# A change to a kernel

A Trainium2 kernel in Tile. Each change is traced through the code before it is run; then its result is given, and at the end why.

## The inputs

From the reference program:

~~~python
D_MODEL = 1024
BATCH = 1
SEQ = 256
DEPTH = 1
CHUNK = 64
Q_BLOCK = 128
ATT_WIDTH = D_MODEL // 2
ATT_HEAD_DIM = 64
ATT_HEADS = ATT_WIDTH // (2 * ATT_HEAD_DIM)
LRU_WIDTH = D_MODEL - ATT_WIDTH
LRU_BLOCKS = 8
LRU_BLOCK_DIM = LRU_WIDTH // LRU_BLOCKS
LRU_C = 8.0
CONV_WIDTH = 4
IN_COLS = 3 * ATT_WIDTH + 2 * LRU_WIDTH
N_EXPERTS = 32
TOP_K = 4
D_EXPERT = D_MODEL
SWIGLU_LIMIT = 7.0
SWIGLU_ALPHA = 1.702
EXPERT_BLOCK = 256
ALPHA = (2.0 * DEPTH) ** 0.25
BETA = (8.0 * DEPTH) ** -0.25
LN_EPS = 1e-5
SUBLN_EPS = 1e-5
kernel_name = "hybrid_diffattn_rglru_moe_deepnorm"
~~~

The reference program's inputs, by name, type and shape:

~~~text
x: float32 [1, 256, 1024]
ln0_g: float32 [1024]
ln0_b: float32 [1024]
w_in: float32 [1, 1024, 2560]
conv_w: float32 [1, 4, 512]
conv_b: float32 [1, 512]
w_rg_a: float32 [1, 8, 64, 64]
b_rg_a: float32 [1, 8, 64]
w_rg_x: float32 [1, 8, 64, 64]
b_rg_x: float32 [1, 8, 64]
lru_lambda: float32 [1, 512]
lam_q1: float32 [1, 64]
lam_k1: float32 [1, 64]
lam_q2: float32 [1, 64]
lam_k2: float32 [1, 64]
subln_g: float32 [1, 128]
w_out: float32 [1, 1024, 1024]
ln1_g: float32 [1, 1024]
ln1_b: float32 [1, 1024]
w_router: float32 [1, 1024, 32]
b_router: float32 [1, 32]
w_gu: float32 [1, 32, 1024, 2048]
b_gu: float32 [1, 32, 2048]
w_down: float32 [1, 32, 1024, 1024]
b_down: float32 [1, 32, 1024]
ln2_g: float32 [1, 1024]
ln2_b: float32 [1, 1024]
~~~

## The kernel

This version passes the check below. Parts that the changes do not touch are left out, as marked.

~~~python
import math
from contextlib import ExitStack
import concourse.bass as bass
import concourse.tile as tile
from concourse import mybir
from concourse._compat import with_exitstack
from concourse.masks import make_identity
F32 = mybir.dt.float32
F32R = mybir.dt.float32r
I32 = mybir.dt.int32
AF = mybir.ActivationFunctionType
OP = mybir.AluOpType
AX = mybir.AxisListType
ENG = mybir.EngineType
P = 128
D = 1024
T = 256
NT = T // P
KT = D // P
H = 4
NE = 32
CAP = 64
OCAP = 32
NX = 15
FIXED = 4
WIDE = 12
ALPHA = 2.0 ** 0.25
EPS = 1e-5
LAM_INIT = 0.8 - 0.6 * math.exp(-0.0)
BIG = 1e30
BIGGEST = 3.4028234663852886e38
NW1 = 6
LATE = 21
NPRE = 4
SLOTS = (0, 0, 0, 0, 2, 1, 0, 4, 0, 5)
NH = 6
NU = 4
FIN = (10, 12)
WARM = 9
SB = 4
LOP = ((0, 2, 3), (1, 3), (1, 3), (0, 1, 3), (0, 1, 2, 3), (0, 2), (1,))
RING = 1024
TKW = dict(schedule_with_timeline_sim=True)
GROUPS = [[e, e + 1] for e in range(0, NE, 2)]
@with_exitstack
def trunk(ctx, tc, x, ln0_g, ln0_b, w_in, conv_w, conv_b, w_rg_a, b_rg_a, w_rg_x, b_rg_x,
          lru_lambda, lam_q1, lam_k1, lam_q2, lam_k2, subln_g, w_out, ln1_g, ln1_b,
          w_router, b_router, w_gu, b_gu, w_down, b_down, ln2_g, ln2_b, out):
    nc = tc.nc
    ctx.enter_context(tc.manual_schedule(engines={ENG.PE, ENG.SP}))
    V, A, PE, G, SP = nc.vector, nc.scalar, nc.tensor, nc.gpsimd, nc.sync
    PSUM = bass.MemoryType.PSUM
    keep = ctx.enter_context(tc.tile_pool(name="keep", bufs=1))
    wpool = ctx.enter_context(tc.tile_pool(name="wpool", bufs=NW1, reuse_waits="tile"))
    sb, sa, sr = ExitStack(), ExitStack(), ExitStack()
    pb = sb.enter_context(tc.tile_pool(name="pb", bufs=1, side="right"))
    pr = sr.enter_context(tc.tile_pool(name="pr", bufs=1, side="right"))
    pa = sa.enter_context(tc.tile_pool(name="pa", bufs=1))
    s1p, s2p = ExitStack(), ExitStack()
    psp = s1p.enter_context(tc.tile_pool(name="psp", bufs=4, space=PSUM, side="right"))
    pss = s2p.enter_context(tc.tile_pool(name="pss", bufs=2, space=PSUM))
    wpool2 = []
    def f32(ap):
        return ap.bitcast(F32)
    def ps1(name):
        return psp.tile([P, 512], F32, tag="ps", name=name)
    def ps2(name):
        return pss.tile([P, 2, 512], F32, tag="sc", name=name)
    acc = [keep.tile([P, D], F32, name=f"acc{t}") for t in range(NT)]
    def kunit(t, name, shape=(P, D)):
        return keep.tile(list(shape), F32, tag=f"K{t}", name=name)
    def unit(tag, name, shape=(P, 4, T), dtype=F32):
        return pa.tile(list(shape), dtype, tag=tag, name=name)
    def wtile(name, pool=0):
        return (wpool, *wpool2)[pool].tile([P, 4096], F32, tag=f"w{pool}", name=name)
    def load_in(c, parts=1, between=()):
        src = w_in[0][:, c * 512:(c + 1) * 512].rearrange("(j p) n -> p j n", p=P)
        ws = []
        ww = wtile(f"win{c}").rearrange("p (h j n) -> p h j n", h=2, j=4)
        for h in range(2):
            w = ww[:, h]
            n = 4 // parts
            for i in range(0, 4, n):
                SP.dma_start(w[:, i:i + n], src[:, 4 * h + i:4 * h + i + n])
            ws.append(w)
            for dst, src_s in between if h == 0 else ():
                SP.dma_start(dst, src_s)
        return ws
    def load_out(c):
        ws = []
        ww = wtile(f"wout{c}").rearrange("p (h j n) -> p h j n", h=2, j=2)
        for h in range(2):
            w = ww[:, h]
            o = c * 512 + h * 256
            SP.dma_start(w, w_out[0][o:o + 256, :].rearrange("(j p) n -> p j n", p=P))
            ws.append(w)
        return ws
    def in_pair(c, jp):
        return win[c][jp // 2][:, 2 * (jp % 2):2 * (jp % 2) + 2]
    tmps = [pa.tile([P, 2, T], F32, tag="s", bufs=SB, name=f"xn{k2}") for k2 in range(SB)]
    wg = unit("W", "wg", (P, 2, 4, P))
    kT = unit("U1", "kT")
    qT = unit("U3", "qT")
    xo = unit("xo", "xo", (P, KT, T), F32R)
    lnb = [unit("A", "g0b", (P, D)), unit("B", "b0b", (P, D))]
    xc = unit("U4", "xc")
    xl = unit("U2", "xl", (P, 4, T + 3))
    distm = pa.tile([P, 384], F32, name="distm")
    lamt = pa.tile([1, 6, 64], F32, tag="s", bufs=SB, name="lamt")
    lamr, lam2 = lamt[:, 0:4], lamt[:, 4:6]
    rows_d = pa.tile([16, P], F32, tag="rows", name="rows_d")
    rows_c = pa.tile([32, P], F32, tag="rows", name="rows_c")
    rows_1 = keep.tile([16, P], F32, name="rows_1")
    row_s = pa.tile([1, P], F32, name="row_s")
    xf = x.rearrange("b (t p) d -> p (b t) d", p=P)
    xt = [kunit(t, f"x{t}") for t in range(NT)]
    for t in range(NT):
        for n in range(2):
            SP.dma_start(xt[t][:, n * 512:(n + 1) * 512], xf[:, t, n * 512:(n + 1) * 512])
    for i, r in enumerate((ln0_g, ln0_b)):
        SP.dma_start(rows_d[8 * i:8 * i + 8, :], r.rearrange("(k c) -> k c", c=P))
    win, wout = {}, {}
    win[0] = load_in(0, 2)
    lams4 = [(lamr[:, i, :], l) for i, l in enumerate((lam_q1, lam_k1, lam_q2, lam_k2))]
    win[1] = load_in(1)
    for dst, src in ((rows_c[0:16, :], conv_w[0].rearrange("w (b c) -> (w b) c", c=P)),
                     (rows_c[16:20, :], conv_b.rearrange("o (b c) -> (o b) c", c=P)),
                     (rows_c[20:24, :], b_rg_a[0].rearrange("(b two) d -> b (two d)", two=2)),
                     (rows_c[24:28, :], b_rg_x[0].rearrange("(b two) d -> b (two d)", two=2)),
                     (rows_c[28:32, :], lru_lambda.rearrange("o (b c) -> (o b) c", c=P))):
        SP.dma_start(dst, src)
    G.memset(wg, 0.0)
    wgs = [(wg[g * 64:(g + 1) * 64, i, :, g * 64:(g + 1) * 64],
            w[0].rearrange("(b two) c d -> two c b d", two=2)[g])
           for i, w in enumerate((w_rg_a, w_rg_x)) for g in range(2)]
    win[3] = load_in(3, between=lams4 + wgs)
    for i, r in enumerate((ln1_g, ln1_b)):
        SP.dma_start(rows_1[8 * i:8 * i + 8, :], r[0].rearrange("(k c) -> k c", c=P))
    SP.dma_start(row_s, subln_g)
    win[2] = load_in(2)
    win[4] = load_in(4)
    wout[0] = load_out(0)
    wr = pb.tile([P, KT, NE], F32, name="wr")
    SP.dma_start(wr.rearrange("p (d j) e -> p d (j e)", j=2), w_router[0].rearrange("(d p j) e -> p d (j e)", p=P, j=2))
    br = pb.tile([1, NE], F32, name="br")
    SP.dma_start(br, b_router)
    bgu = pa.tile([P, 2, 512], F32, tag="atto", name="bgu")
    bgs = [keep.tile([P, 512], F32R, name=f"bgu{i}") for i in range(2)]
    for b in range(2):
        for i in range(4):
            q = 2 * (i % 2) + b
            SP.dma_start(bgu[i * 32:(i + 1) * 32, b], b_gu[0][:, q * 512:(q + 1) * 512])
    wout[1] = load_out(1)
    nchunk = [0]
    W = {}
# ... lines 156 to 158 left out
    def by_register(ex):
        return (w_gu[0][bass.ds(ex, 1)].rearrange("o (d p j) n -> p (o d) (j n)", p=P, j=2),
                w_down[0][bass.ds(ex, 1)].rearrange("o (g b p j) n -> p (o g) b (j n)", g=2, p=P, j=2))
    rows = {}
    def rows_of(e):
        if e not in rows:
            if e < FIXED:
                rows[e] = (w_gu[0, e].rearrange("(d p j) n -> p d (j n)", p=P, j=2),
                           w_down[0, e].rearrange("(g b p j) n -> p g b (j n)", g=2, p=P, j=2))
            else:
                rows[e] = by_register(nc.values_load(who[0][0:1, e:e + 1], engines=[ENG.SP], min_val=0, max_val=NE - 1))
        return rows[e]
    who = []
    def load_chunk():
# ... lines 173 to 177 left out
        if h < NU:
            SP.dma_start(w, gu[:, h])
            for j in range(2):
                W[e, 2 * h + j] = w[:, j * 2 * D:(j + 1) * 2 * D]
            return
        for g in range(2):
            s = down[:, g, h - NU]
            c = KT + 2 * (h - NU) + g
            W[e, c] = w[:, g * 2 * D:(g + 1) * 2 * D]
            for q in (slice(0, D), slice(D, 2 * D)) if (i, g) == (len(seq) - 1, 1) else (slice(0, 2 * D),):
                SP.dma_start(W[e, c][:, q], s[:, q])
    def w_dn(e, m, j, c0, n):
        return W[e, KT + m % 2 * 2 + m // 2][:, j * D + c0:j * D + c0 + n]
    for _ in range(NPRE):
        load_chunk()
    ident = keep.tile([P, P], F32, name="ident")
    make_identity(nc, ident)
    warm = keep.tile([P, 1], F32, name="warm")
    eps_t = keep.tile([P, 1], F32, name="eps_t")
    V.memset(eps_t, EPS)
    zero_t = keep.tile([P, 1], F32, name="zero_t")
    V.memset(zero_t, 0.0)
    A.activation(warm, eps_t, AF.Sqrt)
    ones = keep.tile([P, P], F32, name="ones")
    G.memset(ones, 1.0)
# ... lines 203 to 206 left out
    before = pb.tile([P, P], F32, name="before")
# ... lines 208 to 210 left out
    iota2 = keep.tile([P, 2, CAP], F32, name="iota2")
# ... lines 212 to 214 left out
    def ln_var(st, name, pool):
        mv = pool.tile([P, 2], F32, tag="mv", bufs=2, name=f"mv_{name}")
        V.bn_aggr(mv, st)
        rs = pool.tile([P, 1], F32, tag="rs", bufs=2, name=f"rs_{name}")
        sq[name] = A.activation(rs, mv[:, 1:2], AF.Sqrt, bias=eps_t, scale=1.0)
        return mv, rs
    def ln_finish(st, name, pool):
        mv, rs = ln_var(st, name, pool)
        V.reciprocal(rs, rs)
        return mv, rs
    def split(hi, src, lo, eng=None, act=True):
        if act:
            A.activation(hi, src, AF.Copy)
        else:
            V.tensor_copy(hi, src)
        return (eng or V).tensor_sub(lo, src, f32(hi))
    def bcast_row(ps, rows, j, start=True, stop=True):
        PE.matmul(ps, ident[:16, j:j + 1].to_broadcast([16, P]), rows, start=start, stop=stop, skip_group_check=True)
    def pairs(ap):
        return ap.rearrange("p (d q j) -> p d j q", q=P, j=2)
    def small_transpose(dst, src, ps, rows):
        PE.matmul(ps[:, :rows], src, ident[:rows, :rows], start=True, stop=True)
        V.tensor_copy(dst, ps[:, :rows])
    def pieces(name):
        return [pr.tile([P, 1024], F32R, tag=tag, bufs=n, name=f"{tag}{name}") for tag, n in (("hi", 4), ("lo", 3))]
    halves = {}
    def f32hi(c, jp):
        halves[c, jp] = [t.rearrange("p (j n) -> p j n", j=2) for t in pieces(f"{c}_{jp}")]
        return halves[c, jp][0]
    def split_lo(c, jp):
        hi, lo = halves[c, jp]
        (G if jp in LOP[c] else V).tensor_sub(lo, in_pair(c, jp), f32(hi))
    def split_in(c):
        last = None
        for jp in range(4):
            hi, lo = [t.rearrange("p (j n) -> p j n", j=2) for t in pieces(f"{c}_{jp}")]
            i = split(hi, in_pair(c, jp), lo, G if jp in LOP[c] else V)
            halves[c, jp] = hi, lo
            if jp not in LOP[c]:
                last = i
        return last
    def split_out(c):
        for j in range(4):
            if (c, j) == (1, 3):
                hi = pr.tile([P, 1024], F32R, tag="hi", bufs=4, name="hio1_3")
                lo = keep.tile([P, D], F32R, tag="K1", name="loo1_3")
            else:
                hi, lo = pieces(f"o{c}_{j}")
            split(hi, wout[c][j // 2][:, j % 2], lo, G if j in LOP[5 + c] else V)
            halves[5 + c, j] = hi, lo
    lps = [ps2(f"lnb{i}") for i in range(2)]
    wps = [lps[1][:, i] for i in range(2)]
    def busy(n, ps=None):
        for i in range(n):
            PE.matmul(wps[0][:, :P] if ps is None else ps, ident, ident, start=True, stop=True)
    busy(WARM)
    gb = pa.tile([P, 2, KT], F32, name="gb")
    hold = pr.tile([P, 1024], F32R, tag="hi", bufs=4, name="hold")
    V.memset(f32(hold[:, 0:1]), 0.0)
    xh = pr.tile([P, KT, T], F32R, tag="xh", name="xh")
    pst = [psp.tile([P, 2, T], F32, tag="ps", name=f"xT{k2}") for k2 in range(4)]
    st0 = [pa.tile([P, 2, 6], F32, tag="st", bufs=2, name=f"st0_{t}") for t in range(NT)]
    def stats(t, h):
        V.bn_stats(st0[t][:, h], xt[t][:, h * 512:(h + 1) * 512])
    def rows_n(t, mv, rs):
        V.tensor_scalar(xt[t], xt[t], mv[:, 0:1], rs, op0=OP.subtract, op1=OP.mult)
        for k in range(KT):
            PE.transpose(pst[k // 2][:, k % 2, t * P:(t + 1) * P], xt[t][:, k * P:(k + 1) * P], ident)
    def lnb_rows(i, ks):
        for k in ks:
            bcast_row(lps[i][:, k // 4, k % 4 * P:(k % 4 + 1) * P], rows_d, i * KT + k, k % 4 == 0)
    def scaled(k2):
        tmp = tmps[k2]
        for j in range(2):
            k = 2 * k2 + j
            if k2 % 2 == 0:
                A.activation(tmp[:, j], pst[k2][:, j], AF.Identity, bias=gb[:, 1, k:k + 1], scale=gb[:, 0, k:k + 1])
            else:
                V.tensor_scalar(tmp[:, j], pst[k2][:, j], gb[:, 0, k:k + 1], gb[:, 1, k:k + 1],
                                op0=OP.mult, op1=OP.add)
        if k2 % 2 == 0:
            A.activation(xh[:, 2 * k2:2 * k2 + 2], tmp, AF.Copy)
        else:
            V.tensor_copy(xh[:, 2 * k2:2 * k2 + 2], tmp)
    def rest(k2):
        sl = slice(2 * k2, 2 * k2 + 2)
        return V.tensor_sub(xo[:, sl], tmps[k2], f32(xh[:, sl]))
    with tc.manual_schedule(engines={ENG.DVE, ENG.Activation}):
        stats(0, 0)
        stats(0, 1)
        mv0, rs0 = ln_var(st0[0], "ln0_0", pa)
        stats(1, 0)
        V.reciprocal(rs0, rs0)
        rows_n(0, mv0, rs0)
        stats(1, 1)
        mv1, rs1 = ln_var(st0[1], "ln0_1", pa)
        PE.matmul(wps[1][:, :16], rows_d, ident[:16, :16], start=True, stop=True)
        lnb_rows(0, range(4))
        A.activation(gb.rearrange("p r k -> p (r k)"), wps[1][:, :16], AF.Copy)
        A.activation(f32hi(0, 0), in_pair(0, 0), AF.Copy)
        V.reciprocal(rs1, rs1)
        rows_n(1, mv1, rs1)
        lnb_rows(0, range(4, 8))
        lnb_rows(1, range(8))
        split_lo(0, 0)
        A.activation(f32hi(0, 1), in_pair(0, 1), AF.Copy)
        scaled(1)
        scaled(0)
        rest(0)
        split_lo(0, 1)
        rest(1)
        A.activation(f32hi(0, 2), in_pair(0, 2), AF.Copy)
        split_lo(0, 2)
        scaled(3)
        scaled(2)
        rest(2)
        ln_xo = rest(3)
        ln_hi = A.activation(f32hi(0, 3), in_pair(0, 3), AF.Copy)
        split_lo(0, 3)
    def passes(c, jp, j, k, m):
        hi, lo = halves[c, jp]
        ms = slice(m * P, (m + 1) * P)
        return (hi[:, j, ms], xh[:, k]), (hi[:, j, ms], xo[:, k]), (lo[:, j, ms], xh[:, k])
    def proj(c, ps, ks, ms=(0, 1, 2, 3)):
        for k in ks:
            for m in ms:
                for i, (a, b) in enumerate(passes(c, k // 2, k % 2, k, m)):
                    PE.matmul(ps[m // 2][:, m % 2], a, b, start=k == 0 and m % 2 == 0 and i == 0,
                              stop=k == KT - 1 and i == 2, skip_group_check=True)
    def pj(c):
        return [psp.tile([P, 2, T], F32, tag="ps", name=f"pj{c}_{h}") for h in range(2)]
    with tc.issue_after(ln_hi.ins):
        for i in range(2):
            A.activation(lnb[i].rearrange("p (a b) -> p a b", a=2), lps[i], AF.Copy)
    ps = pj(0)
    proj(0, ps, range(KT))
    for h in range(2):
        A.activation(qT[:, 2 * h:2 * h + 2], ps[h], AF.Copy, scale=0.125)
    lo1 = split_in(1)
    ps = pj(1)
    proj(1, ps, range(KT))
    for h in range(2):
        A.activation(kT[:, 2 * h:2 * h + 2], ps[h], AF.Copy)
    with tc.issue_after(lo1.ins):
        for t in range(NT):
            for n in range(2):
                ns = slice(n * 512, (n + 1) * 512)
                V.tensor_mul(acc[t][:, ns], xt[t][:, ns], lnb[0][:, ns])
                V.tensor_add(acc[t][:, ns], acc[t][:, ns], lnb[1][:, ns])
    lams = pa.tile([1, 2], F32, name="lams")
    lam1 = pa.tile([1, 1], F32, name="lam1")
    lam = pa.tile([P, 1], F32, name="lam")
    with tc.issue_after(ln_xo.ins):
        V.tensor_mul(lam2, lamr[:, 0::2, :], lamr[:, 1::2, :])
    V.tensor_reduce(lams, lam2, axis=AX.X, op=OP.add)
    A.activation(lams, lams, AF.Exp)
    V.tensor_sub(lam1, lams[:, 0:1], lams[:, 1:2])
    V.tensor_scalar(lam1, lam1, LAM_INIT, None, op0=OP.add)
    ps = ps2("ps_lam")[:, 0]
    PE.matmul(ps[:, 0:1], ones[0:1, :], lam1, start=True, stop=True)
    V.tensor_copy(lam, ps[:, 0:1])
# ... lines 376 to 380 left out
    def scores(h):
        sc = ps2(f"sc{h}")
        for qt in range(NT):
            for m in range(2):
# ... lines 385 to 387 left out
        s = pa.tile([P, 2, 384], F32, tag="s", bufs=SB, name=f"s{h}")
        sm[h] = s
        V.scalar_tensor_tensor(s, distm[:, None, :].to_broadcast([P, 2, 384]), -(2.0 ** (-8.0 * (h + 1) / H)),
                               sc[:, :, :384], op0=OP.mult, op1=OP.add)
        mx = pa.tile([P, 2, 2], F32, tag="mx", bufs=2, name=f"mx{h}")
        zs = pa.tile([P, 2, 2], F32, tag="zs", bufs=2, name=f"zs{h}")
# ... lines 394 to 406 left out
    V.memset(xl[:, :, 0:3], 0.0)
    xps = pj(3)
    proj(3, xps, range(0, 1))
    scores(0)
    scores(1)
    proj(3, xps, range(1, 3))
    pc = pa.tile([P, 8, 4], F32, name="pc")
    small_transpose(pc.rearrange("p r b -> p (r b)"), rows_c, ps1("pc_ps"), 32)
    scores(2)
    proj(3, xps, range(3, 5))
    scores(3)
    proj(3, xps, range(5, 8))
    for h in range(2):
        A.activation(xl[:, 2 * h:2 * h + 2, 3:], xps[h], AF.Copy)
    split_in(2)
    for b in range(4):
# ... lines 423 to 426 left out
    csp = pa.tile([P, 4], F32, name="csp")
    e1 = pa.tile([P, 4], F32, name="e1")
    s1 = pa.tile([P, 4], F32, name="s1")
    z1 = pa.tile([P, 4], F32, name="z1")
    h1 = pa.tile([P, 4], F32, name="h1")
    ncsp = pa.tile([P, 4], F32, name="ncsp")
    V.scalar_tensor_tensor(e1, pc[:, 7], -1.0, pc[:, 7], op0=OP.mult, op1=OP.max)
    A.activation(e1, e1, AF.Exp, scale=-1.0)
# ... lines 435 to 449 left out
    vps = [ps1(f"v{t}") for t in range(NT)]
    def values(ks):
        for k in ks:
            hi, lo = halves[2, k // 2]
            for t in range(NT):
                ts = slice(t * P, (t + 1) * P)
                for i, (a, b) in enumerate(((xh[:, k, ts], hi[:, k % 2]), (xo[:, k, ts], hi[:, k % 2]),
                                            (xh[:, k, ts], lo[:, k % 2]))):
                    PE.matmul(vps[t], a, b, start=k == 0 and i == 0, stop=k == KT - 1 and i == 2)
    def weights_t(h):
        ps = ps1(f"aT{h}")
        for i in range(3):
            PE.transpose(ps[:, i * P:(i + 1) * P], sm[h][:, 0, i * P:(i + 1) * P], ident)
        A.activation(sm[h][:, 1], ps[:, :384], AF.Copy)
    r_t = unit("A", "r_t")
    i_t = unit("B", "i_t")
# ... lines 466 to 472 left out
    for which, dst, bi in ((0, r_t, 5), (1, i_t, 6)):
        for h in range(2):
            ps = psp.tile([P, 2, T], F32, tag="ps", name=f"gate{which}_{h}")
            for m in range(2):
                PE.matmul(ps[:, m], wg[:, which, 2 * h + m], xc[:, 2 * h + m], start=True, stop=True)
            for m in range(2):
                b = 2 * h + m
                with tc.issue_after(sm["exp"].ins):
                    sig = A.activation(dst[:, b], ps[:, m], AF.Sigmoid, bias=pc[:, bi, b:b + 1])
        values((6 + which,))
# ... lines 483 to 487 left out
    V.tensor_mul(i_t, i_t, xc)
    with tc.issue_after(sig.ins):
        for b in range(4):
            A.activation(th[:, b], r_t[:, b], AF.Tanh, scale=ncsp[:, b:b + 1])
# ... lines 492 to 494 left out
    V.scalar_tensor_tensor(th, a2, 1.0, th, op0=OP.add, op1=OP.mult)
    with tc.issue_after(v_out.ins):
        for b in range(2):
            V.tensor_copy(bgs[b], bgu[:, b])
            V.tensor_sub(bgs[b][64:128, :], bgu[64:128, b], f32(bgs[b][64:128, :]))
    two = keep.tile([P, 64], F32, name="two")
    G.tensor_add(two, ident[:, 0:64], ident[:, 64:128])
    gps = pj(4)
    proj(4, gps, range(0, 2))
    gsub = pa.tile([P, 1], F32, name="gsub")
    gb1 = keep.tile([P, 2, KT], F32, name="gb1")
    ps = ps1("gb1_ps")
    small_transpose(gsub, row_s, ps, 1)
    V.tensor_scalar(gsub, gsub, 1.0 - LAM_INIT, None, op0=OP.mult)
    ps = ps1("gb1_ps")
    for j in range(2):
        for h in range(2):
            PE.matmul(ps[h * 64:(h + 1) * 64, 8 * j:8 * j + 8], rows_1.rearrange("r (q j) -> r j q", j=2)[:, j],
                      ident[:16, :16].rearrange("r (d h) -> r h d", h=2)[:, h], start=True, stop=True)
    V.tensor_copy(gb1.rearrange("p r (d j) -> p j (r d)", j=2), ps[:, :16].rearrange("p (j q) -> p j q", j=2))
    on = unit("U2", "on", (P, NT, H, P))
    ms = pa.tile([P, NT, H], F32, name="ms")
    op = [ps2(f"op{qt}")[:, 0].rearrange("p (h c) -> p h c", h=H) for qt in range(NT)]
    for qt in range(NT):
        for h in range(H):
            for kt in range(qt + 1):
                PE.matmul(op[qt][:, h], sm[h][:, 1, (qt + kt) * P:(qt + kt + 1) * P], v_sb[:, kt, h * P:(h + 1) * P],
                          start=kt == 0, stop=kt == qt, skip_group_check=True)
    with tc.issue_after(aexp.ins):
        for qt in range(NT):
            for h in range(H):
# ... lines 526 to 528 left out
    for qt in range(NT):
        for h in range(H):
            V.tensor_scalar(on[:, qt, h], op[qt][:, h], ms[:, qt, h:h + 1], None, op0=OP.mult)
    with tc.issue_after(msq.ins):
        A.activation(th, th, AF.Sqrt)
    proj(4, gps, range(2, 6))
    wrg = pb.tile([P, KT, NE], F32, name="wrg")
    wrb = pb.tile([P, KT, NE], F32, name="wrb")
    wsum = pb.tile([P, 2, NE], F32, name="wsum")
    cwb = pb.tile([P, 2, NE], F32, name="cwb")
    G.tensor_mul(wrg, wr, gb1[:, 0, :, None].to_broadcast([P, KT, NE]))
    G.tensor_mul(wrb, wr, gb1[:, 1, :, None].to_broadcast([P, KT, NE]))
    V.tensor_reduce(wsum[:, 0], wrg.rearrange("p k e -> p e k"), axis=AX.X, op=OP.add)
    V.tensor_reduce(wsum[:, 1], wrb.rearrange("p k e -> p e k"), axis=AX.X, op=OP.add)
    atth = pa.tile([P, 4, T], F32R, tag="atth", name="atth")
    atto = pa.tile([P, 4, T], F32R, tag="atto", name="atto")
    for hh in range(2):
        atp = ps2(f"atp{hh}")[:, 0].rearrange("p (h t) -> p h t", h=2)
        for h in range(2):
            for qt in range(NT):
                PE.transpose(atp[:, h, qt * P:(qt + 1) * P], on[:, qt, 2 * hh + h], ident)
        hs = slice(2 * hh, 2 * hh + 2)
        A.activation(atth[:, hs], atp, AF.Identity, bias=zero_t, scale=gsub)
        att_lo = V.scalar_tensor_tensor(atto[:, hs], atp, gsub, f32(atth[:, hs]), op0=OP.mult, op1=OP.subtract)
    with tc.issue_after(att_lo.ins):
        V.tensor_mul(th, th, i_t)
    rec = unit("U4", "rec")
    for b in range(4):
        V.tensor_tensor_scan(rec[:, b], r_t[:, b], th[:, b], 0.0, op0=OP.mult, op1=OP.add)
    split_out(0)
    proj(4, gps, range(6, 8), (0, 1))
    proj(4, gps, range(6, 8), (2, 3))
    gl = kunit(1, "gl", (P, 4, T))
    rech = unit("A", "rech", dtype=F32R)
    reco = unit("B", "reco", dtype=F32R)
    with tc.issue_after(msq.ins):
        for h in range(2):
            hs = slice(2 * h, 2 * h + 2)
# ... lines 567 to 569 left out
    split_out(1)
    ps = ps2("cw_ps")[:, 0]
    PE.matmul(ps[:, :2 * NE], ones, wsum, start=True, stop=False, skip_group_check=True)
    PE.matmul(ps[:, NE:2 * NE], ones[0:1, :], br, start=False, stop=True, skip_group_check=True)
    V.tensor_copy(cwb, ps[:, :2 * NE].rearrange("p (a b) -> p a b", a=2))
    mix = [[ps1(f"mix{t}_{n}") for n in range(2)] for t in range(NT)]
    def out_mm(t, n, h, o, hl, first, last):
        ts, ns = slice(t * P, (t + 1) * P), slice(n * 512, (n + 1) * 512)
        for i, (a, b) in enumerate(((h[:, ts], hl[0][:, ns]), (o[:, ts], hl[0][:, ns]), (h[:, ts], hl[1][:, ns]))):
            PE.matmul(mix[t][n], a, b, start=first and i == 0, stop=last and i == 2)
    for j in range(4):
# ... lines 581 to 583 left out
    def out_rec(t, n, js=range(4)):
        for j in js:
            out_mm(t, n, rech[:, j], reco[:, j], halves[6, j], False, j == 3)
    pgu, begun, picks = [], {}, {}
    sgu, smc = ExitStack(), ExitStack()
    def open_pgu():
        pgu.append(sgu.enter_context(tc.tile_pool(name="pgu", bufs=3, space=PSUM, reuse_waits="tile")))
    swapped = {}
    def at_place(name, e):
        if e >= FIXED:
            return swapped[name]
        return {"pos": posm, "gate": gate, "two": two.rearrange("p (g c) -> p g c", g=2)}[name]
    def begin_gu(e, bs=range(2), pk=None):
        ps = begun.setdefault(e, {})
        if not ps:
            picks[e] = keep.tile([P, 2, CAP], F32R, tag="pick", bufs=2, name=f"pick{e}")
            src = pk[:, :, None] if pk is not None else at_place("two", e)[:, :, e:e + 1]
            A.activation(picks[e], src.to_broadcast([P, 2, CAP]), AF.Copy)
        for b in bs:
            ps[b] = pgu[-1].tile([P, 512], F32, tag="gu", name=f"h{e}_{b}")
            PE.matmul(ps[b], picks[e].rearrange("p g w -> p (g w)"), bgs[b], start=True, stop=False,
                      skip_group_check=True)
    def hint(label, cond):
        tc.mark_branch_hint_location(label, cond, [ENG.PE])
    n1 = [kunit(t, f"n1_{t}") for t in range(NT)]
    rT = pr.tile([P, KT, T], F32, tag="xh", name="rT")
    sel = keep.tile([P, NT, NE], F32, name="sel")
    gate = keep.tile([P, NT, NE], F32, name="gate")
    posm = keep.tile([P, NT, NE], F32, name="posm")
    st1 = [pb.tile([P, 2, 6], F32, tag="st", bufs=2, name=f"st1_{t}") for t in range(NT)]
    def residual(t, n):
        ns = slice(n * 512, (n + 1) * 512)
        V.scalar_tensor_tensor(acc[t][:, ns], acc[t][:, ns], ALPHA, mix[t][n], op0=OP.mult, op1=OP.add)
        V.bn_stats(st1[t][:, n], acc[t][:, ns])
    def rows_t(t, n):
        ps = ps2(f"rT{t}_{n}")[:, 0] if t == 0 else ps1(f"rT{t}_{n}")
        for j in range(4):
            k = n * 4 + j
            PE.transpose(ps[:, j * P:(j + 1) * P], pairs(acc[t])[:, k // 2, k % 2], ident)
        return A.activation(rT[:, n * 4:n * 4 + 4, t * P:(t + 1) * P], ps.rearrange("p (j n) -> p j n", j=4), AF.Copy)
    def logits(t, ps, ks=range(KT)):
        for k in ks:
            PE.matmul(ps, rT[:, k, t * P:(t + 1) * P], wrg[:, k], start=k == 0, stop=k == KT - 1)
    def small(tag, t, n):
        return pb.tile([P, n], F32, tag=tag, bufs=2, name=f"{tag}{t}")
    L, rem = [], []
    def top4(t, ps, mv, rs):
        nm, lb = small("nm", t, 1), small("lb", t, NE)
        m, z = small("m8", t, 8), small("z", t, NE + 4)
        l, r = keep.tile([P, NE + 4], F32, name=f"L{t}"), keep.tile([P, 2], F32, name=f"rem{t}")
# ... lines 634 to 645 left out
    def normal(t, mv, rs, nm=None):
        if nm is None:
            V.tensor_scalar(n1[t], acc[t], mv[:, 0:1], rs, op0=OP.subtract, op1=OP.mult)
        else:
            A.activation(n1[t], acc[t], AF.Identity, bias=nm, scale=rs)
        G.memset(acc[t], 0.0)
# ... lines 652 to 676 left out
    def hot_tile(es, n, tag):
        return keep.tile([P, NT, n], F32, tag=f"S{tag}", name=f"S{es[0]}")
    def hot_rows(S, t, width, pm, eng):
        for i in range(S.shape[-1] // width):
            last = eng.tensor_scalar(S[:, t, i * width:(i + 1) * width], iota2[:, 0, 0:width], pm[:, t, i:i + 1],
                                     None, op0=OP.is_equal)
        return last
    def gather(es, width, pm, eng, tag):
        S = hot_tile(es, len(es) * width, tag)
        for t in range(NT):
            hot_rows(S, t, width, pm, eng)
        return S, [], tag
    def gather_ps(S, ps, k, t, start):
        n = S.shape[-1]
        PE.matmul(ps[:, (k % 4) * n:(k % 4 + 1) * n], pairs(n1[t])[:, k // 2, k % 2], S[:, t],
                  start=start, stop=t == NT - 1, skip_group_check=True)
    def gather_out(S, xg, ps, k):
        n = S.shape[-1]
        o, s = xg[:, k % 4], ps[:, (k % 4) * n:(k % 4 + 1) * n]
        g, b = gb1[:, 0, k:k + 1], gb1[:, 1, k:k + 1]
        if k >= 4:
            V.tensor_scalar(o, s, g, b, op0=OP.mult, op1=OP.add)
        else:
            A.activation(o, s, AF.Identity, bias=b, scale=g)
    def gather_tile(S, tag, half):
        return wk.tile([P, 4, S.shape[-1]], F32, tag=f"xg{tag}", bufs=2 if tag == "o" else 3, name=f"xg{half}")
    def gather_mm(S, xg, tag, half):
        xg.append(gather_tile(S, tag, half))
        ps = mc("xg_ps")
        ks = range(half * 4, half * 4 + 4)
        for k in ks:
            for t in range(NT):
                gather_ps(S, ps, k, t, t == 0)
        for k in ks:
            gather_out(S, xg[half], ps, k)
    pos = [ps1(f"pos{t}")[:, :NE] for t in range(NT)]
    cps = ps1("cnt_ps")
    spx = ExitStack()
    px = spx.enter_context(tc.tile_pool(name="px", bufs=1, space=PSUM, reuse_waits="tile"))
    xps = [px.tile([P, 512], F32, name="xg_ps0")] + [ps1("xg_ps1")] * 3
    S0 = hot_tile(GROUPS[0], 2 * CAP, "g")
    def placed(t):
        V.scalar_tensor_tensor(posm[:, t], pos[t], 1.0, sel[:, t], op0=OP.add, op1=OP.mult)
        return hot_rows(S0, t, CAP, posm, V)
    PE.matmul(pos[0], before, sel[:, 0], start=True, stop=True)
    PE.matmul(pos[1], ones, sel[:, 0], start=True, stop=False)
    placed(0)
    busy(2, cps[:, P:2 * P])
    top4(1, lg[1], mv1, rs1)
    PE.matmul(pos[1], before, sel[:, 1], start=False, stop=True)
# ... lines 727 to 731 left out
    cnt = keep.tile([P, NE], F32, name="cnt")
    with tc.issue_after(hot.ins):
        V.tensor_copy(cnt, cps[:, :NE])
    sr.close()
    sb.close()
    loop = ExitStack()
    wk = loop.enter_context(tc.tile_pool(name="wk", bufs=2, side="right", reuse_waits="tile"))
# ... lines 739 to 745 left out
    for i in range(5):
        wpool2.append(ctx.enter_context(tc.tile_pool(name=f"wpool{i + 2}", bufs=1, reuse_waits="tile")))
        if i == 2:
            bd = wpool2[2].tile([P, 2 * D], F32, name="bd")
    for _ in range(len(SLOTS) - NPRE):
        load_chunk()
    SP.dma_start(bd[:NE, :D], b_down[0])
    SP.dma_start(bd[NE:NE + 1, :D], ln1_b)
    SP.dma_start(bd[:1, D:], ln1_g)
    s1p.close()
    pdn = loop.enter_context(tc.tile_pool(name="pdn", bufs=1, space=PSUM, reuse_waits="tile", side="right"))
    pmc = [smc.enter_context(tc.tile_pool(name="pmc", bufs=3, space=PSUM, reuse_waits="tile", side="right"))]
    def mc(name):
        return pmc[-1].tile([P, 512], F32, tag="gu", name=name)
    def gu_mm(e, xg, o, mid=None):
        if e not in begun or len(begun[e]) < 2:
            begin_gu(e, [b for b in range(2) if b not in begun.get(e, {})])
        ps = begun.pop(e)
        order = [(k, b) for k in range(KT - 2) for b in range(2)]
        order += [(k, b) for b in range(2) for k in range(KT - 2, KT)]
        for i, (k, b) in enumerate(order):
            if mid:
                mid(i)
            for g in range(2):
                c0 = g * D + b * 512
                PE.matmul(ps[b][g * CAP:(g + 1) * CAP], xg[k // 4][:, k % 4, o:o + CAP],
                          W[e, k][:, c0:c0 + 512],
                          start=False, stop=k == KT - 1, skip_group_check=True)
        return ps
    def swiglu(e, ps, b, g):
        ns = slice(b * 256, (b + 1) * 256)
        l = wk.tile([P, 256], F32, tag="l", name=f"l{e}")
        s = wk.tile([P, 256], F32, tag="sg", name=f"sg{e}")
        V.tensor_scalar(g[:, ns], ps[b][:, 0::2], 7.0, None, op0=OP.min)
        A.activation(s, g[:, ns], AF.Sigmoid, scale=1.702)
        V.tensor_scalar(l, ps[b][:, 1::2], 7.0, -7.0, op0=OP.min, op1=OP.max)
        V.scalar_tensor_tensor(l, l, 1.0, g[:, ns], op0=OP.add, op1=OP.mult)
        V.tensor_mul(g[:, ns], l, s)
    def act_t(e, g, b, at):
        ps = mc(f"actT_ps{e}")
        gj = g[:, b * 256:(b + 1) * 256].rearrange("p (u j) -> p j u", j=2)
        for j in range(2):
            PE.transpose(ps[:, j * P:(j + 1) * P], gj[:, j], ident)
        A.activation(at, ps[:, :2 * P].rearrange("p (c n) -> p c n", c=2), AF.Copy)
    def gtile(e):
        return wk.tile([P, 512], F32, tag="g", bufs=1, name=f"g{e}")
    def down_mm(e, at, ps, c):
        b, g = c // 2, c % 2
        for j in range(2):
            for n in range(2):
                gs = slice((n + e) % 2 * CAP, (n + e) % 2 * CAP + CAP)
                PE.matmul(ps[n][gs], at[:, 2 * b + j, g * CAP:(g + 1) * CAP], w_dn(e, 2 * g + b, j, n * 512, 512),
                          start=c + j == 0, stop=c + j == 4, skip_group_check=True)
    def dtiles(e):
        return [pdn.tile([P, 512], F32, tag=f"dn{n}", name=f"y{e}_{n}") for n in range(2)]
    def ytile(e, n):
        return wk.tile([P, 512], F32, tag=f"y{n}", bufs=1, name=f"ysb{e}_{n}")
    def gate_rows(e):
        sg = wk.tile([P, NT, 3 * CAP], F32, tag="sgate", bufs=1, name=f"sgate{e}")
        for i in range(3):
            for t in range(NT):
                o = e + i % 2
                G.tensor_scalar(sg[:, t, i * CAP:(i + 1) * CAP], iota2[:, 0], at_place("pos", e)[:, t, o:o + 1],
                                at_place("gate", e)[:, t, o:o + 1], op0=OP.is_equal, op1=OP.mult)
        return sg
    def gate_t(e, sg):
        ps = mc(f"gt_ps{e}").rearrange("p (n t) -> p n t", n=2)
        for n in range(2):
            for t in range(NT):
                PE.transpose(ps[:, n, t * P:(t + 1) * P], sg[:, t, n * CAP:n * CAP + P], ident)
        gt = wk.tile([P, 2, T], F32, tag="gtT", bufs=1, name=f"gtT{e}")
        A.activation(gt, ps, AF.Copy)
        return gt
    def combine(t, n, y, gt, pp):
        PE.matmul(pp, gt[:, n, t * P:(t + 1) * P], y, start=True, stop=True)
        ns = slice(n * 512, (n + 1) * 512)
        V.tensor_add(acc[t][:, ns], acc[t][:, ns], pp)
    star = wk.tile([P, NE], F32, tag="star", bufs=1, name="star")
    start = wk.tile([P, NE], F32, tag="start", bufs=1, name="start")
    upto = wk.tile([P, NE], F32, tag="upto", bufs=1, name="upto")
    posx = wk.tile([P, NT, NE], F32, tag="posx", bufs=1, name="posx")
    todo_x = wk.tile([1, NX + 1], I32, tag="todo_x", bufs=1, name="todo_x")
    def plan():
        def tmp(n=1):
            return wk.tile([P, n, NE], F32, tag="l", bufs=2, name="tmp")
        m8 = wk.tile([P, 8], F32, tag="mx", bufs=1, name="m8")
# ... lines 832 to 838 left out
        lst = wk.tile([1, NE + 1], F32, tag="pm", name="lst")
# ... lines 840 to 848 left out
        who.append(wk.tile([1, NE + 1], I32, tag="who", bufs=1, name="who"))
        V.tensor_copy(who[0], lst)
        sw = star[:, None, :].to_broadcast([P, 2, NE])
        for name in ("pos", "gate", "two"):
            src = at_place(name, 0)
            dst = swapped[name] = wk.tile([P, 2, NE], F32, tag=f"{name}_s", bufs=1, name=f"{name}_s")
            d = tmp(2)
            V.tensor_sub(d, src[:, :, WIDE:WIDE + 1].to_broadcast([P, 2, NE]), src)
            V.tensor_mul(d, d, sw)
            V.tensor_add(dst, src, d)
# ... lines 859 to 861 left out
    def plan_rest():
        xs = wk.tile([P, NE], F32, tag="sg", name="xs")
        past = wk.tile([P, NE], F32, tag="l", bufs=2, name="past")
# ... lines 865 to 874 left out
        le = wk.tile([1, NX, NE], F32, tag="l", bufs=2, name="le")
        lst = wk.tile([1, NX + 1], F32, tag="pm", name="lst")
        V.tensor_tensor(le, upto[:1, None, :].to_broadcast([1, NX, NE]),
                        iota2[:1, 0, :NX, None].to_broadcast([1, NX, NE]), op=OP.is_lt)
        V.tensor_copy(lst[:, 0:1], upto[:1, NE - 1:])
        V.tensor_reduce(lst[:, 1:], le, axis=AX.X, op=OP.add)
        V.tensor_scalar(lst[:, 1:], lst[:, 1:], float(NE - 1), None, op0=OP.min)
        V.tensor_copy(todo_x, lst)
    def extra(i):
        key = f"x{i}"
        gu, down = by_register(nc.values_load(todo_x[0:1, i + 1:i + 2], engines=[ENG.SP], min_val=0, max_val=NE - 1))
        for h in range(NH):
            w = wtile(f"w{key}_{h}", SLOTS[nchunk[0] % len(SLOTS)] if i == 0 else (2, 1, 4, 5)[(6 * i + h) % 4])
            nchunk[0] += 1
            if h < NU:
                SP.dma_start(w, gu[:, h])
                for j in range(2):
                    W[key, 2 * h + j] = w[:, j * 2 * D:(j + 1) * 2 * D]
            else:
                for g in range(2):
                    c = KT + 2 * (h - NU) + g
                    W[key, c] = w[:, g * 2 * D:(g + 1) * 2 * D]
                    SP.dma_start(W[key, c], down[:, g, h - NU])
        m = wk.tile([P, NE], F32, tag="mx", bufs=1, name=f"m{key}")
        V.tensor_scalar(m, upto, float(i), None, op0=OP.is_gt)
        V.scalar_tensor_tensor(m, start, float(i), m, op0=OP.is_le, op1=OP.mult)
        pm, gm = [wk.tile([P, NT], F32, tag=tag, bufs=1, name=f"{tag}{key}") for tag in ("pmx", "gmx")]
        for dst, src in ((pm, posx), (gm, gate)):
            tmp = wk.tile([P, NT, NE], F32, tag="l", bufs=2, name=f"t{key}")
            V.tensor_mul(tmp, src, m[:, None, :].to_broadcast([P, NT, NE]))
            V.tensor_reduce(dst, tmp, axis=AX.X, op=OP.add)
        V.tensor_scalar(pm, pm, -float(i * CAP), None, op0=OP.add)
        tmp = wk.tile([P, 2, NE], F32, tag="l", bufs=2, name=f"p{key}")
        pk = wk.tile([P, 2], F32, tag="pkx", bufs=1, name=f"pk{key}")
        V.tensor_mul(tmp, two.rearrange("p (g c) -> p g c", g=2), m[:, None, :].to_broadcast([P, 2, NE]))
        V.tensor_reduce(pk, tmp, axis=AX.X, op=OP.add)
        S = hot_tile([key], 2 * CAP, "g")[:, :, :CAP]
        sg = wk.tile([P, NT, 2 * CAP], F32, tag="sg", bufs=2, name=f"sgate{key}")
# ... lines 913 to 918 left out
        for half in range(2):
            ps = mc("xg_ps")
            ks = range(half * 4, half * 4 + 4)
            for k in ks:
                for t in range(NT):
                    gather_ps(S, ps, k, t, t == 0)
            for k in ks:
                gather_out(S, xg[half], ps, k)
        ps = mc(f"gt_ps{key}")
        for t in range(NT):
            PE.transpose(ps[:, t * P:(t + 1) * P], sg[:, t], ident)
        gt = wk.tile([P, T], F32, tag="gto", bufs=1, name=f"gtT{key}")
        A.activation(gt, ps[:, :T], AF.Copy)
        begin_gu(key, pk=pk)
        h = gu_mm(key, xg, 0)
# ... lines 934 to 936 left out
        at = wk.tile([P, 4, P], F32, tag="actT", bufs=1, name=f"actT{key}")
        for b in range(2):
            act_t(key, g, b, at[:, 2 * b:2 * b + 2])
        ps = mc(f"y{key}")
        for c in range(4):
            b, g = c // 2, c % 2
            for j in range(2):
                for n in range(2):
                    PE.matmul(ps[n * CAP:(n + 1) * CAP], at[:, 2 * b + j, g * CAP:(g + 1) * CAP],
                              w_dn(key, 2 * g + b, j, n * 512, 512),
                              start=c + j == 0, stop=c + j == 4, skip_group_check=True)
        y = ytile(key, 1)
        A.activation(y, ps, AF.Copy)
        for t in range(NT):
            for n in range(2):
                ns = slice(n * CAP, (n + 1) * CAP)
                PE.matmul(fps[t][n], gt[ns, t * P:(t + 1) * P], y[ns], start=False, stop=True, skip_group_check=True)
    wide = {}
    def at_wide(label, *parts):
        with tc.If(wide["n"] > CAP, preferred_fallthrough_block=True, label=label):
            for part in parts:
                part()
    def wide_begin():
        e = WIDE
        pm = wk.tile([P, NT, 1], F32, tag="pm", name="pmw")
# ... lines 962 to 965 left out
        sg = wk.tile([P, NT, P], F32, tag="sg", name="sgatew")
        for t in range(NT):
            V.tensor_scalar(sg[:, t, :OCAP], iota2[:, 0, 0:OCAP], pm[:, t, 0:1], at_place("gate", e)[:, t, e:e + 1],
                            op0=OP.is_equal, op1=OP.mult)
            V.tensor_copy(sg[:, t, OCAP:].rearrange("p (g c) -> p g c", c=OCAP),
                          sg[:, t, None, :OCAP].to_broadcast([P, P // OCAP - 1, OCAP]))
        ps = mc("gtw_ps")
        for t in range(NT):
            PE.transpose(ps[:, t * P:(t + 1) * P], sg[:, t], ident)
        gt = wk.tile([P, T], F32, tag="gto", bufs=1, name="gtTw")
        A.activation(gt, ps[:, :T], AF.Copy)
        pick = wk.tile([P, 2, P], F32R, tag="l", name="pickw")
        V.memset(f32(pick), 0.0)
# ... lines 979 to 981 left out
        for b in range(2):
            PE.matmul(h, pick[:, b], bgs[b], start=b == 0, stop=False, skip_group_check=True)
        wide.update(xg=xg[1], gt=gt, h=h)
    def wide_mm(d):
        for k in (2 * d, 2 * d + 1):
            for g in range(P // OCAP):
                PE.matmul(wide["h"][g * OCAP:(g + 1) * OCAP], wide["xg"][k // 4][:, k % 4], W[WIDE, k][:, g * 512:(g + 1) * 512],
                          start=False, stop=k == KT - 1, skip_group_check=True)
    def wide_act():
        wide["g"] = wk.tile([P, 256], F32, tag="go", bufs=1, name="gw")
        swiglu("w", [wide["h"]], 0, wide["g"])
    def wide_down():
        ng, n = P // OCAP, 256
        ao = wk.tile([P, 2, P], F32, tag="l", name="actTw")
        act_t("w", wide["g"], 0, ao)
        ps = mc("yw_ps")
# ... lines 998 to 1002 left out
        y = wk.tile([P, n], F32, tag="l", name="yw")
# ... lines 1004 to 1012 left out
    def extras(n, i=0):
        with tc.If(n > i, preferred_fallthrough_block=True, label=f"extra{i}"):
            extra(i)
            if i < NX - 1:
                extras(n, i + 1)
    where = {e: (i, j) for i, g in enumerate(GROUPS) for j, e in enumerate(g)}
    xgs = {0: (S0, [xg0], "g")}
    def need(i, eng, half):
        if i < len(GROUPS):
            es = GROUPS[i]
            if i not in xgs:
                xgs[i] = gather(es, CAP, at_place("pos", es[0])[:, :, es[0]:es[-1] + 1], eng, "g")
            gather_mm(*xgs[i], half)
    def start_acc(n):
        w = bd
        ns = slice(n * 512, (n + 1) * 512)
        gT = wk.tile([NE + 1, T], F32, tag="l", name=f"gT{n}")
        ps = mc(f"gT{n}")
# ... lines 1031 to 1050 left out
    def ahead(e, h):
        while nchunk[0] < min(len(seq), NH * e + h + len(SLOTS)):
            load_chunk()
    def first(e, mid=None):
        gi, gj = where[e]
        ps = gu_mm(e, xgs[gi][1], gj * CAP, mid)
        ahead(e, NU)
        g = gtile(e)
        for b in range(2):
            swiglu(e, ps, b, g)
        return g
    def finish(t):
        if pend:
            for n in range(2):
                combine(t, n, pend[0][n], pend[1], mc(f"cb{e}_{n}"))
    pend = None
    for e in range(NE - 1):
# ... lines 1068 to 1085 left out
        at = wk.tile([P, 4, P], F32, tag="actT", bufs=1, name=f"actT{e}")
# ... lines 1087 to 1108 left out
    pgu.append(loop.enter_context(tc.tile_pool(name="pend", bufs=2, space=PSUM, reuse_waits="tile")))
    pmc.append(pgu[-1])
    pfin = loop.enter_context(tc.tile_pool(name="pfin", bufs=1, space=PSUM, reuse_waits="tile"))
    fps = [[pfin.tile([P, 512], F32, tag=f"fin{t}_{n}", name=f"fin{t}_{n}") for n in range(2)] for t in range(NT)]
    def fin(t, a, b, ns=range(2), start=False, stop=False):
        for n in ns:
            PE.matmul(fps[t][n], a if a is ident else a[:, n, t * P:(t + 1) * P],
                      b[n] if a is not ident else b[:, n * 512:(n + 1) * 512],
                      start=start, stop=stop, skip_group_check=True)
# ... lines 1118 to 1126 left out
    at2 = wk.tile([P, 4, P], F32, tag="xgg", bufs=3, name=f"actT{e}")
# ... lines 1128 to 1136 left out
    of = out.rearrange("b (t p) d -> p (b t) d", p=P)
# ... lines 1138 to 1146 left out
    st2 = [wk.tile([P, 2, 6], F32, tag="st2", name=f"st2_{t}") for t in range(NT)]
    def scaled_rows(t, n):
        ns = slice(n * 512, (n + 1) * 512)
        mv, rs = ln2[t]
        V.scalar_tensor_tensor(acc[t][:, ns], fps[t][n], mv[:, 0:1], lnc[0][:, ns], op0=OP.subtract, op1=OP.mult)
        V.scalar_tensor_tensor(acc[t][:, ns], acc[t][:, ns], rs, lnc[1][:, ns], op0=OP.mult, op1=OP.add)
    with tc.manual_schedule(engines={ENG.DVE, ENG.Activation}):
# ... lines 1154 to 1163 left out
        nm = wk.tile([P, 1], F32, bufs=1, name="nm")
# ... lines 1165 to 1169 left out
        A.activation(a, fps[1][1], AF.Identity, bias=nm, scale=rs)
# ... lines 1171 to 1179 left out
_INS = ['x', 'ln0_g', 'ln0_b', 'w_in', 'conv_w', 'conv_b', 'w_rg_a', 'b_rg_a', 'w_rg_x', 'b_rg_x',
        'lru_lambda', 'lam_q1', 'lam_k1', 'lam_q2', 'lam_k2', 'subln_g', 'w_out', 'ln1_g', 'ln1_b',
        'w_router', 'b_router', 'w_gu', 'b_gu', 'w_down', 'b_down', 'ln2_g', 'ln2_b']
_OUTS = [((1, 256, 1024), 'float32')]
def kernel(**inputs):
# ... lines 1185 to 1191 left out
    for name in _INS:
        a = _np.ascontiguousarray(inputs[name])
        arrays[f"in_{name}_dram"] = a
        args.append(nc.dram_tensor(f"in_{name}_dram", a.shape, _mybir.dt.from_np(a.dtype), kind="ExternalInput").ap())
    for i, (shape, dtype) in enumerate(_OUTS):
        dt = _mybir.dt.from_np(_np.dtype(dtype))
        args.append(nc.dram_tensor(f"out_{i}_dram", shape, dt, kind="ExternalOutput").ap())
# ... lines 1199 to 1203 left out
~~~

## The check

Each version is built for the chip and then run in the instruction-level simulator with its race detector on. The run must end, and the outputs must be finite and agree with the reference within bounds. A version can fail by a data race, a semaphore race, a deadlock, NaN or inf, wrong values, a read of memory that it has not written, or a refusal by the build. The simulator fills memory that was never written with NaN and refuses most reads of bytes that still belong to an earlier tile. Tile gives a tile its slot at its first write; tiles of one tag take their slots in the order in which the code first writes them, while other ready work may be reordered; a deadlock over slots is found when the kernel is built.

## Change 1, to the kernel above

~~~diff
--- before.py
+++ after.py
@@ -315,7 +315,6 @@
         V.reciprocal(rs1, rs1)
         rows_n(1, mv1, rs1)
         lnb_rows(0, range(4, 8))
-        lnb_rows(1, range(8))
         split_lo(0, 0)
         A.activation(f32hi(0, 1), in_pair(0, 1), AF.Copy)
         scaled(1)
@@ -343,11 +342,14 @@
                               stop=k == KT - 1 and i == 2, skip_group_check=True)
     def pj(c):
         return [psp.tile([P, 2, T], F32, tag="ps", name=f"pj{c}_{h}") for h in range(2)]
+    ps = pj(0)
+    for k2 in range(4):
+        proj(0, ps, (2 * k2, 2 * k2 + 1))
+        if k2 < 2:
+            lnb_rows(1, range(4 * k2, 4 * k2 + 4))
     with tc.issue_after(ln_hi.ins):
         for i in range(2):
             A.activation(lnb[i].rearrange("p (a b) -> p a b", a=2), lps[i], AF.Copy)
-    ps = pj(0)
-    proj(0, ps, range(KT))
     for h in range(2):
         A.activation(qT[:, 2 * h:2 * h + 2], ps[h], AF.Copy, scale=0.125)
     lo1 = split_in(1)
~~~

### Trace

1. The diff, hunk by hunk.
- Hunk 1 removes `lnb_rows(1, range(8))` from the DVE/Activation manual block: eight PE matmuls into `lps[1]` (pool `pss`, tag "sc", two banks), reading `ident` and `rows_d`.
- Hunk 2 moves `ps = pj(0)` and `proj(0, ...)` above the two `lnb` copies, cuts `proj` into four calls, and puts `lnb_rows(1, ...)` after the first two. It touches tag "ps" of `psp` (4 slots), `lps[1]`, `halves[0, *]`, `xh`, `xo`.

2. Indices of `proj`. The calls run k = (0,1), (2,3), (4,5), (6,7), the same order as `range(KT)`. `start=k == 0 and m % 2 == 0 and i == 0` is set on the first matmul of `ps[0]` (m=0) and of `ps[1]` (m=2). m=1 and m=3 find their bits clear at k=0, i=0 and overwrite. `stop` falls at k=7, i=2.

3. Indices of `lnb_rows(1, ...)`. k2=0 gives k=0..3: `lps[1][:, 0, ...]`, columns 0:128 up to 384:512, rows j = 8..11, start at k=0. k2=1 gives k=4..7: `lps[1][:, 1]`, rows 12..15, start at k=4. Both banks are fully written, rows of `ln0_b`, all below 16.

4. Does the start flag at k=0 or k=4 clear the bits of the open `pj0` groups? The Trainium skill, PSUM — Partial Sum Buffer, states that a first matmul clears bits only in the bank holding its output. `lps[1]` is in `pss`, `pj0_h` in `psp`, both pools open at once, so the banks differ. Conversely the `proj` starts occur at k=0 only, before either broadcast group begins, and each broadcast group is four consecutive matmuls.

5. Stale bits in `lps[1]`. `busy(WARM)` wrote `wps[0][:, :P]`, bank 0; k=0 has start and overwrites columns 0:128, k=1..3 overwrite on clear bits. Bank 1 holds `wps[1][:, :16]`; k=4 clears and overwrites likewise. No old value is added.

6. Is `gb` read out before bank 1 is overwritten? `A.activation(gb..., wps[1][:, :16], AF.Copy)` is traced before the k=4 matmul on the same tile, so Tile's write-after-read edge covers it, as a same-bank pair of two engines. The matmuls of k2=0 also need `xh`, produced by `scaled`, which reads `gb`; k=4 is queued behind them.

7. Does the moved read have its writer? `A.activation(lnb[i]..., lps[i], AF.Copy)` now stands after the loop, so both `lnb_rows(1, ...)` calls are traced before it. `lps[0]` is completed by `lnb_rows(0, range(4, 8))` in the block. The slot of `lps[1]` is still taken at `busy`.

8. Slots and cycles. PE is under `manual_schedule`, so its order is: transposes into `pst[0..3]`, `proj` k=0,1, broadcast 0..3, `proj` k=2,3, broadcast 4..7, `proj` k=4..7. `pj0_0` and `pj0_1` are the fifth and sixth tiles of tag "ps" and need two `pst` slots released by `scaled(k2)`. These need `gb` and the transposes, all earlier on PE. Removed with hunk 1: the wait of those matmuls on the `gb` copy at that place, which nothing else needs.

9. Can the `lnb` copy block ScalarE in a cycle? It is queued after `ln_hi` through `issue_after`. The copy of `lps[1]` now waits on PE for k=0..3 of `proj`, which need `xh[:, 0:4]`, `xo[:, 0:4]` (`rest(0)`, `rest(1)`), and `halves[0, 0]`, `halves[0, 1]`. The ScalarE parts are ahead of `ln_hi` in the manual block. k=4..7 need `halves[0, 2]`, `halves[0, 3]`: "lo" has 3 slots, so lo of jp=3 waits for the readers of lo jp=0, the matmuls k=0,1. "hi" has 4 slots with `hold` first, so `ln_hi` needs `hold` released after its memset, or at worst k=0,1 done; neither depends on the `lnb` copy. Destination `lnb` is the first tile of tags "A" and "B". Its readers, the `acc` multiplies and adds, come after `lo1` and feed nothing in `proj(0)`.

10. Release of `lps`. Both "sc" slots free after the copies; the next tile `ps_lam` is written on PE after `proj(1)`. ScalarE may queue `qT` copies or `split_in(1)` work ahead of the copies; these wait on the `win[1]` loads and on `proj(0)` matmuls, neither of which waits on "sc". The bodies of `scores` are partly left out; they follow `ps_lam`. No operand, shape or allocation is new.

11. No fault was found. The riskiest access is the k=4 matmul with start into `lps[1][:, 1]` amid open `pj0` groups and over the `gb` source; the separate pool in `ps2` and the earlier `gb` copy close it. The forecast is a pass.

Verdict before the run: it passes the check (chance of passing: 93 in 100).

### Result

The version deadlocked.

~~~text
DeadlockException: Deadlock detected!
Tile pick2_1716 (needed by I-1717, InstActivation from kernel.py::603) is waiting for a slot of tag 'pick' of pool 'keep' (bufs=2); all of that tag's slots are held by pick0_1316, pick1_1553.
Tile rows_c_95 (needed by I-114, InstDMACopy from kernel.py::131) is waiting for a slot of tag 'rows' of pool 'pa' (bufs=1); all of that tag's slots are held by rows_d_94.
If the tiles on a line above must be live at the same time, raise bufs= for their tag or give some of them another tag.
  line 1201, in kernel: with _tile.TileContext(nc, **TKW) as tc:
~~~

## Trying a fix

The message has `rows_c` waiting for the one "rows" slot, held by `rows_d`; the `pick` line likely shows only work stalled behind it. Moving `lnb_rows(1, ...)` into the `proj` loop makes the last readers of `rows_d` wait for `xh`. `scaled` makes `xh` through `tmps`, tag "s". `lamt` shares that tag and is written earlier in the code, by `lams4` inside `load_in(3)`, so the first `tmps` write waits for those DMAs. They sit behind `rows_c` on the manually ordered SP queue: `rows_c`, `rows_d`, `proj`, `scaled`, `lamt`, `rows_c`. A repair must break this ring. Issuing `lams4` before `rows_c` does so without the 512 bytes per partition of a second "rows" slot, and keeps the matmul order.

~~~diff
--- before.py
+++ after.py
@@ -123,5 +123,5 @@
     win[0] = load_in(0, 2)
     lams4 = [(lamr[:, i, :], l) for i, l in enumerate((lam_q1, lam_k1, lam_q2, lam_k2))]
-    win[1] = load_in(1)
+    win[1] = load_in(1, between=lams4)
     for dst, src in ((rows_c[0:16, :], conv_w[0].rearrange("w (b c) -> (w b) c", c=P)),
                      (rows_c[16:20, :], conv_b.rearrange("o (b c) -> (o b) c", c=P)),
@@ -134,5 +134,5 @@
             w[0].rearrange("(b two) c d -> two c b d", two=2)[g])
            for i, w in enumerate((w_rg_a, w_rg_x)) for g in range(2)]
-    win[3] = load_in(3, between=lams4 + wgs)
+    win[3] = load_in(3, between=wgs)
     for i, r in enumerate((ln1_g, ln1_b)):
         SP.dma_start(rows_1[8 * i:8 * i + 8, :], r[0].rearrange("(k c) -> k c", c=P))
~~~

`lamt` gets its slot before SP reaches `rows_c`, so `scaled`, `proj` and both broadcasts need nothing queued behind `rows_c`, and `rows_d` is released. Slot counts and space are unchanged: `lamt`, `xn1`, `xn0` and `xn3` fill tag "s", and `xn2` can reuse a slot after `rest(0)` or `rest(1)`. SP may hold later loads longer, which can shift the schedule and expose another ordering fault; that weighs less than the ring now cut. Chance of passing: 87 in 100.

The patched version passed the check.

The pass bears out the ring through tag "s": with the four `lams4` loads ahead of `rows_c`, the moved matmuls keep their place; the patched version was not run on a chip. It cures the fault for the check. The second half of `win[1]` now queues behind those loads, and `rows_c` with all later SP work still waits for `proj` k = 0..3. A tag of its own for `lamt` is another place to mend, untested.

## Why change 1 failed

By the check's rule, tiles of one tag are first written in code order, so a slot wait can tie a computation to a load that it never reads. In the original kernel each reader of `rows_d` preceded `proj` on PE and needed nothing from `scaled`. The "rows" slot could therefore be released, and SP could reach `lamt`, before any `tmps` write.

On a chip. The build stops while the instructions are being ordered, so no program exists and nothing reaches a chip.

The trace in hindsight. Step 1 noted that the moved matmuls read `rows_d`, but no step visited that tile's tag. Step 8 listed as removed only "the wait of those matmuls on the `gb` copy at that place, which nothing else needs". The adjacent lines `rows_d = pa.tile([16, P], F32, tag="rows", name="rows_d")` and `rows_c = pa.tile([32, P], F32, tag="rows", name="rows_c")`, in a pool with `bufs=1`, show what a later reader holds up: the `rows_c` load and the SP work behind it.

Step 8 also said of `scaled(k2)`: "These need `gb` and the transposes, all earlier on PE." That leaves out the first-write order of tag "s", which puts `lamt` before every `tmps` tile. Step 9 counted the "hi" and "lo" slots but took `xh` as given. Step 11 placed the risk at the k=4 matmul into `lps[1][:, 1]`. The bank arguments of steps 4 and 5 hold, and the patched version passed with those matmuls where the change put them.

To carry over. When a reader is moved later on a queue of fixed order, look up the tag of every tile it reads and find the next tile waiting for that slot. Then follow what stands behind that tile's first write, including first-write order within other tags, back to the instructions now ahead of the moved reader.
